# A change to a kernel

A Trainium2 kernel in Tile. Each change is traced through the code before it is run; then its result is given, and at the end why.

## The inputs

From the reference program:

~~~python
D_MODEL = 1024
BATCH = 1
SEQ = 256
DEPTH = 2
ATT_HEAD_DIM = 64
ATT_HEADS = D_MODEL // ATT_HEAD_DIM
ATT_WIDTH = ATT_HEADS * ATT_HEAD_DIM
ROT_DIM = ATT_HEAD_DIM // 4
ROPE_THETA = 500000.0
MOBA_BLOCK = 256
MOBA_TOPK = 3
MOBA_Q_CHUNK = 16
SSM_EXPAND = 2
D_INNER = SSM_EXPAND * D_MODEL
SSM_HEAD_DIM = 64
SSM_HEADS = D_INNER // SSM_HEAD_DIM
SSM_GROUPS = 8
SSM_STATE = 128
SSM_CONV = 4
SSM_CHUNK = 256
XBC_DIM = D_INNER + 2 * SSM_GROUPS * SSM_STATE
D_FF = 4 * D_MODEL
ALPHA = (2 * DEPTH) ** 0.25
BETA = (8 * DEPTH) ** -0.25
LN_EPS = 1e-5
RMS_EPS = 1e-5
IN_SPLITS = (ATT_WIDTH, ATT_WIDTH, ATT_WIDTH, D_INNER, XBC_DIM, SSM_HEADS, D_MODEL, D_MODEL)
IN_WIDTH = sum(IN_SPLITS)
kernel_name = 'moba_ssd_gated_hybrid_deepnorm'
_drawn_inputs = setup_inputs
def setup_inputs(seed: int = 0) -> dict:
    key = jax.random.key(seed)
    ks = jax.random.split(key, 20)
    f32 = jnp.float32
    def nrm(k, shape, scale):
        return jax.random.normal(k, shape, f32) * scale
    x = jax.random.normal(ks[0], (BATCH, SEQ, D_MODEL), f32)
    start = jax.random.randint(ks[1], (BATCH, 1), 0, 1024)
    positions = (start + jnp.arange(SEQ)[None, :]).astype(jnp.int32)
    ln1_g = 1.0 + nrm(ks[2], (DEPTH, D_MODEL), 0.02)
    ln1_b = nrm(ks[3], (DEPTH, D_MODEL), 0.02)
    w_in = nrm(ks[4], (DEPTH, D_MODEL, IN_WIDTH), D_MODEL ** -0.5)
    conv_w = nrm(ks[5], (DEPTH, SSM_CONV, XBC_DIM), SSM_CONV ** -0.5)
    conv_b = nrm(ks[6], (DEPTH, XBC_DIM), 0.01)
    u = jax.random.uniform(ks[7], (DEPTH, SSM_HEADS), f32)
    dt0 = jnp.exp(u * (math.log(0.1) - math.log(0.001)) + math.log(0.001))
    dt_bias = dt0 + jnp.log(-jnp.expm1(-dt0))
    a_log = jnp.log(jax.random.uniform(ks[8], (DEPTH, SSM_HEADS), f32, 1.0, 16.0))
    d_skip = 1.0 + nrm(ks[9], (DEPTH, SSM_HEADS), 0.1)
    ssm_norm_w = 1.0 + nrm(ks[10], (DEPTH, D_INNER), 0.02)
    w_attn_proj = nrm(ks[11], (DEPTH, ATT_WIDTH, D_MODEL), BETA * ATT_WIDTH ** -0.5)
    w_ssm_proj = nrm(ks[12], (DEPTH, D_INNER, D_MODEL), BETA * D_INNER ** -0.5)
    w_out = nrm(ks[13], (DEPTH, D_MODEL, D_MODEL), BETA * D_MODEL ** -0.5)
    ln2_g = 1.0 + nrm(ks[14], (DEPTH, D_MODEL), 0.02)
    ln2_b = nrm(ks[15], (DEPTH, D_MODEL), 0.02)
    w_up = nrm(ks[16], (DEPTH, D_MODEL, D_FF), D_MODEL ** -0.5)
    w_down = nrm(ks[17], (DEPTH, D_FF, D_MODEL), BETA * D_FF ** -0.5)
    return {'x': x, 'positions': positions, 'ln1_g': ln1_g, 'ln1_b': ln1_b, 'w_in': w_in,
            'conv_w': conv_w, 'conv_b': conv_b, 'dt_bias': dt_bias, 'a_log': a_log,
            'd_skip': d_skip, 'ssm_norm_w': ssm_norm_w, 'w_attn_proj': w_attn_proj,
            'w_ssm_proj': w_ssm_proj, 'w_out': w_out, 'ln2_g': ln2_g, 'ln2_b': ln2_b,
            'w_up': w_up, 'w_down': w_down}
def setup_inputs(seed=0):
    import zlib
    import numpy as np
    out = dict(_drawn_inputs(seed))
    spreads = {}
    factors = {'conv_b': 8.0, 'd_skip': 5.714, 'ssm_norm_w': 22.735, 'w_attn_proj': 3.102}
    for name, (base, spread) in spreads.items():
        noise = np.random.default_rng([zlib.crc32(name.encode()), seed]).standard_normal(out[name].shape)
        drawn = base * np.exp(spread * noise) if base else spread * noise
        out[name] = __import__('jax').numpy.asarray(drawn.astype(out[name].dtype))
    for name, factor in factors.items():
        out[name] = (out[name] * factor).astype(out[name].dtype)
    return out
~~~

## The kernel

This version passes the check below. Parts that the changes do not touch are left out, as marked.

~~~python
import math
from collections import defaultdict
from contextlib import ExitStack
import numpy as np
import concourse.bass as bass
import concourse.tile as tile
from concourse import mybir
from concourse._compat import with_exitstack
F32 = mybir.dt.float32
F32R = mybir.dt.float32r
I32 = mybir.dt.int32
AF = mybir.ActivationFunctionType
OP = mybir.AluOpType
D = 1024
S = 256
DEPTH = 2
ALPHA = float(np.float32((2 * DEPTH) ** 0.25))
EPS = 1e-5
# ... lines 19 to 36 stand in the diff
    rest = 2.0 * math.pi
    out = []
    for _ in range(n):
        if rest == 0.0:
            break
        e = math.floor(math.log2(abs(rest)))
        q = 2.0 ** (e - bits + 1)
        p = round(rest / q) * q
        out.append(p)
# ... lines 46 to 48 left out
def trunk(ctx: ExitStack, tc: tile.TileContext, x, xT, pos, w, pch, hp, lnp, out):
    nc = tc.nc
    PSUM = bass.MemoryType.PSUM
    consts = ctx.enter_context(tc.tile_pool(name="consts", bufs=1))
    sb = ctx.enter_context(tc.tile_pool(name="sb", bufs=1))
    ps = ctx.enter_context(tc.tile_pool(name="ps", bufs=1, space=PSUM))
    dram = ctx.enter_context(tc.tile_pool(name="dram", bufs=1, space=bass.MemoryType.DRAM))
    ctx.enter_context(tc.manual_schedule())
    slots = {}
# ... lines 58 to 61 left out
    W = {}
    def at(s, fn, *a, **k):
        steps[int(s)].append(lambda: fn(*a, **k))
    busy = set()
    def res(s):
        s = int(s)
        while s in busy:
            s += 1
        busy.add(s)
        return s
    def u_tile(name, dt=F32, shape=(128, 2, CHUNK)):
        return sb.tile(list(shape), dt, name=name, tag="u", bufs=U_BUFS)
    def new_acc(name):
        return ps.tile([128, CHUNK], F32, name=name, tag="acc", bufs=4)
    def new_yav(name):
        return ps.tile([128, CHUNK], F32, name=name, tag="yav", bufs=2)
    def new_tmp(name):
        return ps.tile([128, CHUNK], F32, name=name, tag="tmp", bufs=2)
    raws = {}
    def load_half(key):
        L, h = key
        raws[key] = u_tile(f"raw{L}_{h}", shape=(128, HALF))
        nc.sync.dma_start(out=raws[key], in_=w[L * HALVES + h])
    def high_half(key):
        L, h = key
        hi = u_tile(f"whi{L}_{h}", F32R, (128, HALF))
        nc.scalar.copy(out=hi, in_=raws[key])
        W[key] = hi
    def low_half(key):
        L, h = key
        lo = u_tile(f"wlo{L}_{h}", F32R, (128, HALF))
        nc.vector.tensor_tensor(out=lo, in0=raws.pop(key), in1=W[key].bitcast(F32), op=OP.subtract)
        W[key] = (W[key], lo)
    def need(L, h, s, early=None):
        low = s - LOW_AHEAD if early is None else early
        lows[low].append((L, h))
        highs[low - 2].append((L, h))
        loads[low - 2 - LOAD_AHEAD].append((L, h))
    def mm3(o, xh, xl, wh, wl, first, last):
        nc.tensor.matmul(o, xh, wh, start=first, stop=False)
        nc.tensor.matmul(o, xh, wl, start=False, stop=False)
        nc.tensor.matmul(o, xl, wh, start=False, stop=last)
    def cols(base, L, h0, src, alloc, nk=KD, outer_from=None, quiet=False):
        g = {}
        outer_from = nk if outer_from is None else outer_from
        def one(t, k):
            if "o" not in g:
                g["o"] = alloc()
            wh, wl = W[L, h0 + k // 2]
            c = (k % 2) * CHUNK
            xh, xl, kk = src(k)
            mm3(g["o"][t], xh[:, kk, t * 128:t * 128 + 128], xl[:, kk, t * 128:t * 128 + 128],
                wh[:, c:c + CHUNK], wl[:, c:c + CHUNK], k == 0, k == nk - 1)
        def slot(pairs):
            for t, k in pairs:
                one(t, k)
        s = base
        for k in range(0, outer_from):
            if k % 2 == 0:
                need(L, h0 + k // 2, s)
            slots[s] = (slot, [(0, k), (1, k)])
            s += 1
        for t in range(2):
            for k in range(outer_from, nk, 2):
                if t == 0:
                    need(L, h0 + k // 2, s, base - 12 + k if quiet else None)
                slots[s] = (slot, [(t, k), (t, k + 1)])
                s += 1
        return g
    def acc_pair(name):
        def f():
            f.tile = [new_acc(name + "a"), new_acc(name + "b")]
            return f.tile
        return f
    def yav_pair(name):
        return lambda: [new_yav(name + "a"), new_yav(name + "b")]
    def rows(base, L, h0, k0, accs, src, outer=False):
        def one(t, n, k):
            wh, wl = W[L, h0 + k - k0]
            xh, xl, kk = src(k)
            mm3(accs()[n, t], xh[:, kk, t * 128:t * 128 + 128], xl[:, kk, t * 128:t * 128 + 128],
                wh[:, n * CHUNK:n * CHUNK + CHUNK], wl[:, n * CHUNK:n * CHUNK + CHUNK], k == 0, k == KF - 1)
        def slot(todo):
            for a in todo:
                one(*a)
        if not outer:
            for i in range(4):
                need(L, h0 + i, base + 2 * i)
                for t in range(2):
                    slots[base + 2 * i + t] = (slot, [(t, 0, k0 + i), (t, 1, k0 + i)])
            return
        for i in range(4):
            need(L, h0 + i, base + i // 2)
        s = base
        for t in range(2):
            for n in range(2):
                for i in (0, 2):
                    slots[s] = (slot, [(t, n, k0 + i), (t, n, k0 + i + 1)])
                    s += 1
    ident = consts.tile([128, 128], F32, name="ident")
    nc.gpsimd.memset(ident, 0.0)
    nc.gpsimd.affine_select(out=ident, in_=ident, pattern=[[-1, 128]], compare_op=OP.not_equal,
# ... lines 164 to 171 stand in the diff
        for c in (0, 256):
            nc.gpsimd.affine_select(out=cmask[:, c:c + 128], in_=cmask[:, c:c + 128], pattern=[[1, 128]],
                                    compare_op=OP.is_ge, fill=0.0, base=0, channel_multiplier=-1)
# ... lines 175 to 180 stand in the diff
                sb.tile([128, KD, S], F32R, name=name + "l", tag="xl", bufs=1))
    X = {}
    X[0] = new_x("x0")
    xraw = {}
    def load_x(j):
        xraw[j] = u_tile(f"xraw{j}", shape=(128, 2, S))
        nc.sync.dma_start(out=xraw[j], in_=xT[:, 2 * j:2 * j + 2, :])
    def split_x(j):
        hi = X[0][0][:, 2 * j:2 * j + 2, :]
        nc.scalar.copy(out=hi, in_=xraw[j])
        nc.vector.tensor_tensor(out=X[0][1][:, 2 * j:2 * j + 2, :], in0=xraw[j], in1=hi.bitcast(F32),
                                op=OP.subtract)
    def load_x_tok():
        nc.gpsimd.dma_start(out=x_tok, in_=x.rearrange("(t p) d -> p t d", p=128))
    cos2 = consts.tile([128, 2, 16], F32, name="cos2")
    sin2 = consts.tile([128, 2, 16], F32, name="sin2")
    def rope_tables():
        posi = consts.tile([128, 2], I32, name="posi")
        nc.gpsimd.dma_start(out=posi, in_=pos)
        posf = consts.tile([128, 2], F32, name="posf")
# ... lines 201 to 222 left out
    def split_psum(s, hi, lo, src):
        nc.scalar.copy(out=hi, in_=src)
        if s is None:
            nc.vector.tensor_tensor(out=lo, in0=src, in1=hi.bitcast(F32), op=OP.subtract)
            return
        at(s, lambda: nc.vector.tensor_tensor(out=lo, in0=src, in1=hi.bitcast(F32), op=OP.subtract))
    def new_T(name):
        return (u_tile(name + "h", F32R, (128, 4, S)), u_tile(name + "l", F32R, (128, 4, S)))
    def transpose_half(s, dst, src, t, j, name):
        tp = new_tmp(name).rearrange("p (k s) -> p k s", k=4)
        for k in range(4):
            nc.tensor.transpose(tp[:, k, :], src[:, k * 128:k * 128 + 128], ident)
        split_psum(s, dst[0][:, j:j + 4, t * 128:t * 128 + 128], dst[1][:, j:j + 4, t * 128:t * 128 + 128], tp)
    def transpose_pair(src, c, name):
        tp = new_tmp(name).rearrange("p (k s) -> p k s", k=2)
        for k in range(2):
            for t in range(2):
                nc.tensor.transpose(tp[:, k, t * 128:t * 128 + 128],
                                    src[:, t, c + k * 128:c + k * 128 + 128], ident)
        return tp
    def rstd_of(dst, src, n):
        nc.gpsimd.tensor_tensor(out=dst, in0=src, in1=mhalf[:, 0:n], op=OP.pow)
    class Norm:
# ... lines 246 to 248 left out
        def part(self, t, n):
# ... lines 250 to 252 left out
            xs = x_tok[:, t, n * CHUNK:n * CHUNK + CHUNK]
# ... lines 254 to 256 left out
        def scale(self, t):
# ... lines 258 to 261 left out
            for n in range(2):
                xs = x_tok[:, t, n * CHUNK:n * CHUNK + CHUNK]
                nc.vector.scalar_tensor_tensor(out=xs, in0=xs, scalar=mv[:, 0:1], in1=gb[n][:, 0, :],
                                               op0=OP.subtract, op1=OP.mult)
                nc.vector.scalar_tensor_tensor(out=xs, in0=xs, scalar=mv[:, 3:4], in1=gb[n][:, 1, :],
                                               op0=OP.mult, op1=OP.add)
                if self.final:
                    eng = nc.sync if n == 0 else nc.scalar
                    eng.dma_start(out=out[t * 128:t * 128 + 128, n * CHUNK:n * CHUNK + CHUNK], in_=xs)
        def turn(self, t, n):
            transpose_half(None, X[self.xn], x_tok[:, t, n * CHUNK:n * CHUNK + CHUNK], t, 4 * n,
                           f"{self.name}x{t}{n}")
    def load_ln(dst, L, which):
        for n in range(2):
            g = u_tile(f"ln{L}{which}{n}")
            for j in range(2):
                nc.gpsimd.dma_start(out=g[:, j, :], in_=_bcast_rows(
                    lnp, ((L * 2 + which) * 2 + j) * D + n * CHUNK, CHUNK))
            dst.append(g)
    def plan_layer(L):
        B = L * SLOTS
        P = {}
# ... lines 284 to 302 stand in the diff
            gemm_ct(P["dtp"][:, 0:S], 4, half)
        def dt_evac():
            P["dtc"] = sb.tile([32, S], F32, name=f"dtc{L}", tag="csT", bufs=2)
            nc.scalar.copy(out=P["dtc"], in_=P["dtp"][0:32, 0:S])
        def dt_tok():
            dtp = new_tmp(f"dtt{L}")
            for t in range(2):
                nc.tensor.transpose(dtp[:, t * 32:t * 32 + 32], P["dtc"][:, t * 128:t * 128 + 128],
                                    ident[0:32, 0:32])
            P["dtp"] = dtp
        def dt_softplus():
            hpt, dtp = P["hp"], P["dtp"]
            aneg = sb.tile([128, 32], F32, name=f"aneg{L}", tag="aneg", bufs=1)
            dt = sb.tile([128, 2, 32], F32, name=f"dt{L}", tag="dt", bufs=2)
            dw = sb.tile([128, 4, 64], F32, name=f"dw{L}", tag="dw", bufs=1)
            P["dt"] = dt
            dt2 = dt.rearrange("p t h -> p (t h)")
            nc.vector.tensor_tensor(out=dt, in0=dtp[:, 0:64].rearrange("p (t h) -> p t h", t=2),
                                    in1=hpt[:, 0, :].unsqueeze(1).to_broadcast([128, 2, 32]), op=OP.add)
            nc.vector.scalar_tensor_tensor(out=dw[:, 0, :], in0=dt2, scalar=-1.0, in1=dt2, op0=OP.mult, op1=OP.min)
# ... lines 323 to 339 left out
        def dt_sums():
# ... lines 341 to 347 left out
            P["csd"] = dram.tile([32, S], F32, name=f"csd{L}", tag="csd", bufs=2)
# ... lines 349 to 358 left out
        for half in range(2):
# ... lines 360 to 367 left out
        cacc, c4s = {}, {}
# ... lines 369 to 372 left out
        def conv_taps(i, first):
            if i % 4 == 0 and first:
                c4s[i // 4] = u_tile(f"cv{L}_{i // 4}", shape=(128, 4, S))
            pc, c, o = P["pc"], c4s[i // 4][:, i % 4, :], cacc[i][:, 0:S]
# ... lines 377 to 386 left out
        xs_t, cbm = {}, {}
        def xs_turn(b, t):
            if t == 0:
                xs_t[b] = u_tile(f"xs{L}{b}")
            tp = new_tmp(f"xtp{L}{b}{t}")
            for i in range(4):
                nc.tensor.transpose(tp[:, i * 128:i * 128 + 128], c4s[b][:, i, t * 128:t * 128 + 128], ident)
            nc.scalar.copy(out=xs_t[b][:, t, :], in_=tp)
        def cb_make(g):
            c4 = c4s[4 + g // 2]
            bt, ct = c4[:, 2 * (g % 2), :], c4[:, 2 * (g % 2) + 1, :]
            cp = new_tmp(f"cbp{L}{g}")
            nc.tensor.matmul(cp[:, 0:256], bt[:, 0:128], ct, start=True, stop=True)
            nc.tensor.matmul(cp[:, 256:384], bt[:, 128:256], ct[:, 128:256], start=True, stop=True)
            cbm[g] = sb.tile([128, 384], F32, name=f"cb{L}{g}", tag="cb", bufs=8)
            nc.vector.tensor_tensor(out=cbm[g], in0=cp[:, 0:384], in1=cmask, op=OP.mult)
        for i in range(32):
            need(L, 5 + i, XB + 2 * i)
            for half in range(2):
                slots[XB + 2 * i + half] = (conv_slot, i, half)
            at(XB + 2 * i + 2, conv_taps, i, True)
            at(XB + 2 * i + 3, conv_taps, i, False)
        for b in range(8):
            r = XB + 8 * b + 8
            at(r + 3, conv_silu, b)
            for j in range(2):
# ... lines 413 to 429 stand in the diff
            for t in range(2):
                nc.scalar.copy(out=tk[:, t, :], in_=f.tile[t])
        def qk_rope(which, c):
            tk = T[which + "s", c]
            rt = sb.tile([128, 2, 8, 16], F32, name=f"{which}r{L}{c}", tag="rope", bufs=1)
            t4 = tk.rearrange("p t (h d) -> p t h d", h=8)
            for o in range(2):
                nc.vector.tensor_tensor(
                    out=rt[:, :, :, 8 * o:8 * o + 8], in0=t4[:, :, :, 8 - 8 * o:16 - 8 * o],
                    in1=sin2[:, :, 8 * o:8 * o + 8].unsqueeze(2).to_broadcast([128, 2, 8, 8]), op=OP.mult)
            a = t4[:, :, :, 0:16]
            nc.vector.tensor_tensor(out=a, in0=a, in1=cos2.unsqueeze(2).to_broadcast([128, 2, 8, 16]), op=OP.mult)
            nc.vector.tensor_tensor(out=a, in0=a, in1=rt, op=OP.add)
        def qk_turn(which, c, j):
            if j == 0:
                T[which, c] = u_tile(f"{which}T{L}{c}", shape=(128, 4, S))
            tp = transpose_pair(T[which + "s", c], 256 * j, f"{which}tp{L}{c}{j}")
            eng = nc.scalar.copy if j == 0 else nc.vector.tensor_copy
            eng(out=T[which, c][:, 2 * j:2 * j + 2, :], in_=tp)
        def v_evac(c, f):
            T["v", c] = u_tile(f"v{L}{c}")
            for t in range(2):
# ... lines 452 to 535 stand in the diff
            E["pb", p] = sb.tile([128, 2, S], F32, name=f"pb{L}_{p}", tag="pb", bufs=3)
            nc.sync.dma_start(out=E["pb", p].rearrange("p i s -> p (i s)"),
                              in_=P["csd"][2 * p:2 * p + 2, :].rearrange("h s -> (h s)").partition_broadcast(128))
        def ss_seg(p):
            pb = E.pop(("pb", p))
            e = sb.tile([128, 2, 384], F32, name=f"ev{L}_{p}", tag="e3", bufs=2)
            cst = P["cst"]
            for i in range(2):
                h = 2 * p + i
                for t in range(2):
                    nc.vector.tensor_scalar(out=e[:, i, 256 * t:256 + 128 * t], in0=pb[:, i, 128 * t:256],
                                            scalar1=cst[:, t, h:h + 1], scalar2=0.0,
                                            op0=OP.subtract, op1=OP.min)
            E[p] = e
        def ss_exp(p):
            nc.scalar.activation(E[p], E[p], AF.Exp)
        def ss_mask(p):
            e, dt, cb = E[p], P["dt"], cbm[p // 2]
            for i in range(2):
                h = 2 * p + i
                for t in range(2):
                    r = slice(256 * t, 256 + 128 * t)
                    nc.vector.scalar_tensor_tensor(out=e[:, i, r], in0=e[:, i, r], scalar=dt[:, t, h:h + 1],
                                                   in1=cb[:, r], op0=OP.mult, op1=OP.mult)
# ... lines 560 to 622 stand in the diff
            at(s, ss_seg, p)
            at(s + 1, ss_exp, p)
            at(s + 3, ss_mask, p)
# ... lines 626 to 679 stand in the diff
            f = acc_pair(f"acc_o{L}{n}")
            fo.append(f)
            cols(B + 226 + 8 * n, L, 113 + 4 * n, lambda k: (*mT[k // 4], k % 4), f, outer_from=0)
        nm1 = Norm(f"la{L}", lambda n, t: fo[n].tile[t], lambda: gb1, 2 * L + 1, False)
        def new_x_at(i):
            X[i] = new_x(f"x{i}")
        at(B + 230, new_x_at, 2 * L + 1)
        at(B + 231, nm1.part, 0, 0)
        at(B + 234, nm1.part, 1, 0)
        for t in range(2):
            e = B + 238 + 4 * t
            at(e, nm1.part, t, 1)
            at(e, nm1.scale, t)
            at(e + 3, nm1.turn, t, 0)
            at(e + 4, nm1.turn, t, 1)
            busy.update((e + 3, e + 4))
        M = B + 242
        hT, hr = {}, {}
        msrc = lambda k: (X[2 * L + 1][0], X[2 * L + 1][1], k)
        def up_relu(c, t, o):
            if t == 0:
                hr[c] = u_tile(f"rl{L}{c}")
            nc.scalar.activation(hr[c][:, t, :], o, AF.Relu)
        def up_square(c, t):
            r = hr[c][:, t, :]
            nc.vector.tensor_tensor(out=r, in0=r, in1=r, op=OP.mult)
        def up_turn(s, t):
            if t == 0:
                hT[0] = new_T(f"hT{L}0")
            transpose_half(s, hT[0], hr[0][:, t, :], t, 0, f"hTt{L}{t}")
        g = cols(M, L, 121, msrc, yav_pair(f"up{L}0"), outer_from=0, quiet=True)
        for t in range(2):
            at(M + 8 + t, lambda t=t: up_relu(0, t, g["o"][t]))
            at(M + 10 + t, up_square, 0, t)
            r = res(M + 12 + t)
            at(r, up_turn, r + 1, t)
        ub = {}
        def up_slot(c, i, half):
# ... lines 718 to 724 stand in the diff
            nc.scalar.copy(out=hT[c][0][:, 2 * j:2 * j + 2, :], in_=hr[c][:, j, :].rearrange("p (k s) -> p k s", k=2))
        def up_low(c, j):
            nc.vector.tensor_tensor(out=hT[c][1][:, 2 * j:2 * j + 2, :],
                                    in0=hr[c][:, j, :].rearrange("p (k s) -> p k s", k=2),
                                    in1=hT[c][0][:, 2 * j:2 * j + 2, :].bitcast(F32), op=OP.subtract)
        for c in range(1, 8):
            base = M + 8 + 16 * (c - 1)
            for i in range(4):
                need(L, 125 + 8 * (c - 1) + i, base + 2 * i)
                for half in range(2):
                    slots[base + 2 * i + half] = (up_slot, c, i, half)
            for j in range(2):
                e = base + 4 + 4 * j
# ... lines 738 to 771 left out
    for L in range(DEPTH):
# ... lines 773 to 782 left out
    for d in (highs, lows):
        first = d.pop(-3)
        for j, key in enumerate(first):
            d[-3 + j].insert(0, key)
    for s in range(START, DEPTH * SLOTS + 10):
# ... lines 788 to 794 left out
            load_half(key)
        if s in slots:
            fn, *a = slots[s]
            fn(*a)
def _cols(m, c0, n):
    kb = m.shape[0] // 256
    a = m[:, c0:c0 + n * CHUNK].reshape(kb, 2, 128, n, CHUNK)
    return a.transpose(3, 0, 2, 1, 4).reshape(n * kb, 128, HALF)
# ... lines 803 to 809 stand in the diff
    X = 5120
    order = [128 * i for i in range(16)]
    for g in range(8):
# ... lines 813 to 831 stand in the diff
        for c in range(7):
            halves.append(_tiles(up, [(c + 1) * CHUNK + 128 * i for i in range(4)]))
            halves.append(down[4 * c:4 * c + 4])
# ... lines 835 to 842 stand in the diff
        "x": x,
        "xT": x.T.reshape(KD, 128, S).transpose(1, 0, 2),
        "pos": f["positions"].reshape(2, 128).T,
        "w": np.concatenate(halves, axis=0),
        "pch": np.stack(pch),
        "hp": np.stack(hp),
        "lnp": np.stack(lnp),
    }
def kernel(**inputs):
# ... lines 852 to 855 left out
    for name, a in _layout(inputs).items():
        a = np.ascontiguousarray(a)
        arrays[f"in_{name}_dram"] = a
        args.append(nc.dram_tensor(f"in_{name}_dram", a.shape, mybir.dt.from_np(a.dtype), kind="ExternalInput").ap())
    args.append(nc.dram_tensor("out_0_dram", (S, D), F32, kind="ExternalOutput").ap())
# ... lines 861 to 864 left out
~~~

## The check

Each version is built for the chip and then run in the instruction-level simulator with its race detector on. The run must end, and the outputs must be finite and agree with the reference within bounds. A version can fail by a data race, a semaphore race, a deadlock, NaN or inf, wrong values, a read of memory that it has not written, or a refusal by the build. The simulator fills memory that was never written with NaN and refuses most reads of bytes that still belong to an earlier tile. Tile gives a tile its slot at its first write; tiles of one tag take their slots in the order in which the code first writes them, while other ready work may be reordered; a deadlock over slots is found when the kernel is built. The race detector takes semaphore waits and drains, with what follows from them, as order. Queue order serves between TensorE's matmuls and transposes, except in the row-tile case below; on another engine it does not order a compute instruction's write after an earlier compute instruction's read, whatever the distance. It also counts as data races, when nothing orders them, two engines on one PSUM bank and 32-partition quadrant, reads included; two matmuls from different row tiles of one tiling mode into one bank and quadrant; and two Pool instructions in which different Q7 cores both read or both write the same 16 partitions, the cores being counted from each operand's start partition. A wait on an engine's compute instruction covers its earlier compute instructions. Most reads of SBUF or PSUM bytes last written under another tensor's name are refused, padding included.

## Change 1, to the kernel above

~~~diff
--- before.py
+++ after.py
@@ -19,18 +19,18 @@
 NEG = -1.0e30
 KD = D // 128
 CHUNK = 512
-NP = 32 * 5 + 16
+NP = 32 * 5 + 16 + 16
 HALVES = 185
 HALF = 1024
 KF = 32
 SLOTS = 370
-U_BUFS = 33
+U_BUFS = 31
 Y_BUFS = 4
 LOAD_AHEAD = 8
 LOW_AHEAD = 4
 START = -10
-AT0, AT_STRIDE = 102, 4.4
-SS0, SS_STRIDE = 80, 7.0
+AT0 = (95, 106, 117, 128, 139, 149, 159, 168)
+SS0, SS_STRIDE = 72, 6.9
 def _bcast_rows(ap, offset, n):
     return bass.AP(tensor=ap.tensor, offset=ap.offset + offset, ap=[[0, 128], [1, n]])
 def _two_pi_pieces(n, bits):
@@ -164,8 +164,8 @@
                             fill=1.0, base=0, channel_multiplier=1)
     cmask = consts.tile([128, 384], F32, name="cmask")
     amask = consts.tile([128, 384], F32, name="amask")
-    mhalf = consts.tile([128, 8], F32, name="mhalf")
-    junk = consts.tile([128, 256], F32, name="junk")
+    mhalf = consts.tile([128, S], F32, name="mhalf")
+    ones = consts.tile([128, 128], F32R, name="ones")
     def late_consts():
         nc.gpsimd.memset(cmask, 1.0)
         nc.gpsimd.memset(amask, 0.0)
@@ -175,6 +175,7 @@
             nc.gpsimd.affine_select(out=amask[:, c:c + 128], in_=amask[:, c:c + 128], pattern=[[-1, 128]],
                                     compare_op=OP.is_ge, fill=NEG, base=0, channel_multiplier=1)
         nc.gpsimd.memset(mhalf, -0.5)
+        nc.vector.tensor_scalar(out=ones, in0=mhalf[:, 0:128], scalar1=-2.0, scalar2=None, op0=OP.mult)
     x_tok = consts.tile([128, 2, D], F32, name="x_tok")
     def new_x(name):
         return (sb.tile([128, KD, S], F32R, name=name + "h", tag="xh", bufs=1),
@@ -284,19 +285,22 @@
         def load_params():
             P["pc"] = sb.tile([128, NP], F32, name=f"pc{L}", tag="pc", bufs=2)
             nc.gpsimd.dma_start(out=P["pc"], in_=pch[L])
-            P["hp"] = sb.tile([128, 3, 32], F32, name=f"hpt{L}", tag="hpt", bufs=2)
-            nc.gpsimd.dma_start(out=P["hp"], in_=bass.AP(tensor=hp.tensor, offset=hp.offset + L * 96,
-                                                         ap=[[0, 128], [32, 3], [1, 32]]))
+            P["hp"] = sb.tile([128, 2, 32], F32, name=f"hpt{L}", tag="hpt", bufs=2)
+            nc.gpsimd.dma_start(out=P["hp"], in_=bass.AP(tensor=hp.tensor, offset=hp.offset + L * 64,
+                                                         ap=[[0, 128], [32, 2], [1, 32]]))
         at(B - 40 if L else START, load_params)
         xsrc = lambda k: (X[2 * L][0], X[2 * L][1], k)
-        def gemm_ct(o, h, half, xs=None):
+        def gemm_ct(o, h, half, src=None, k0=None, nh=1):
             wh, wl = W[L, h]
-            xh, xl = xs or X[2 * L]
-            for k in range(4 * half, 4 * half + 4):
-                a, b = wh[:, k * 128:k * 128 + 128], wl[:, k * 128:k * 128 + 128]
-                nc.tensor.matmul(o, a, xh[:, k, :], start=(k == 0), stop=False)
-                nc.tensor.matmul(o, a, xl[:, k, :], start=False, stop=False)
-                nc.tensor.matmul(o, b, xh[:, k, :], start=False, stop=(k == KD - 1))
+            src = src or xsrc
+            k0 = 4 * half if k0 is None else k0
+            for i in range(4):
+                k, c = k0 + i, (4 * half + i) * 128
+                xh, xl, kk = src(k)
+                a, b = wh[:, c:c + 128], wl[:, c:c + 128]
+                nc.tensor.matmul(o, a, xh[:, kk, :], start=(k == 0), stop=False)
+                nc.tensor.matmul(o, a, xl[:, kk, :], start=False, stop=False)
+                nc.tensor.matmul(o, b, xh[:, kk, :], start=False, stop=(k == 8 * nh - 1))
         def dt_slot(half):
             if half == 0:
                 P["dtp"] = new_acc(f"dtp{L}")
@@ -413,17 +417,7 @@
                 if b < 4:
                     at(res(r + 6 + j), xs_turn, b, j)
                 else:
-                    at(res(r + 5 + j), cb_make, 2 * (b - 4) + j)
-        zs = {}
-        def z_evac(c, f):
-            zs[c] = u_tile(f"z{L}{c}")
-            for t in range(2):
-                nc.scalar.activation(zs[c][:, t, :], f.tile[t], AF.Silu)
-        for c in range(4):
-            base, h0 = ((B, 0), (B + 122, 61), (B + 130, 65), (B + 138, 69))[c]
-            f = acc_pair(f"acc_z{L}{c}")
-            cols(base, L, h0, xsrc, f, outer_from=0 if (c == 0 and L) else None, quiet=True)
-            at(base + 8, z_evac, c, f)
+                    at(res(r + 6 + j), cb_make, 2 * (b - 4) + j)
         T = {}
         def qk_evac(which, c, f):
             tk = T[which + "s", c] = u_tile(f"{which}s{L}{c}")
@@ -452,84 +446,110 @@
                 nc.scalar.copy(out=T["v", c][:, t, :], in_=f.tile[t])
         for c in range(2):
             for i, which in enumerate("qkv"):
-                base = B + 74 + 24 * c + 8 * i
+                j = 3 * c + i
+                base = B + 74 + 8 * (j - 1) if j else B
                 f = acc_pair(f"acc_{which}{L}{c}")
-                cols(base, L, 37 + 12 * c + 4 * i, xsrc, f)
+                cols(base, L, 37 + 4 * (j - 1) if j else 0, xsrc, f,
+                     outer_from=0 if (j == 0 and L) else None, quiet=True)
                 if which == "v":
                     at(base + 8, v_evac, c, f)
                 else:
+                    late = 14 if (j == 0 and not L) else 0
                     at(base + 8, qk_evac, which, c, f)
-                    at(base + 9, qk_rope, which, c)
-                    at(res(base + 11), qk_turn, which, c, 0)
-                    at(res(base + 12), qk_turn, which, c, 1)
+                    at(base + 9 + late, qk_rope, which, c)
+                    at(res(base + 13 + late), qk_turn, which, c, 0)
+                    at(res(base + 14 + late), qk_turn, which, c, 1)
+        def ct_bank(base, h0, c0, c1, name, src, nh=1):
+            g = {}
+            def slot(c, half):
+                if c == c0 and half == 0:
+                    g["o"] = new_acc(f"acc_{name}{L}_{c}")
+                o = g["o"][:, (c - c0) * S:(c - c0) * S + S]
+                gemm_ct(o, h0 + nh * c + half // 2, half % 2, src, 4 * half, nh)
+            for c in range(c0, c1):
+                for half in range(2 * nh):
+                    s = base + 2 * nh * c + half
+                    if half % 2 == 0:
+                        need(L, h0 + nh * c + half // 2, s)
+                    slots[s] = (slot, c, half)
+            return g
+        zs, ga, gs = {}, {}, {}
+        def act_evac(d, b, banks, func, name):
+            d[b] = u_tile(f"{name}{L}{b}", shape=(128, 4, S))
+            for j in range(2):
+                nc.scalar.activation(d[b][:, 2 * j:2 * j + 2, :].rearrange("p k s -> p (k s)"), banks[j]["o"], func)
+        for d, name, base, h0, n, func in ((zs, "z", B + 114, 57, 4, AF.Silu), (ga, "ga", B + 146, 73, 2, AF.Sigmoid),
+                                           (gs, "gs", B + 162, 81, 2, AF.Sigmoid)):
+            for b in range(n):
+                banks = [ct_bank(base, h0, 4 * b + 2 * j, 4 * b + 2 * j + 2, name, None) for j in range(2)]
+                at(base + 8 * b + 8, act_evac, d, b, banks, func, name)
         G = {}
         attT = {}
         def at_scores(h):
-            g = h // 4
-            if h % 4 == 0:
-                G[g] = dict(rs=sb.tile([128, 2, 4], F32, name=f"rs{L}{g}", tag="rs", bufs=2),
-                            nm=sb.tile([128, 2, 4], F32, name=f"nm{L}{g}", tag="nm", bufs=2))
             c, p0, hh = h // 8, 64 * (h % 2), h % 8
             qh, kh = T["q", c][p0:p0 + 64, hh // 2, :], T["k", c][p0:p0 + 64, hh // 2, :]
             sp = new_tmp(f"sp{L}_{h}")
             nc.tensor.matmul(sp[:, 0:128], qh[:, 0:128], kh[:, 0:128], start=True, stop=True)
             nc.tensor.matmul(sp[:, 128:384], qh[:, 128:256], kh, start=True, stop=True)
-            e = sb.tile([128, 384], F32, name=f"pe{L}_{h}", tag="e15", bufs=2)
-            j = h % 4
+            e = sb.tile([128, 384], F32, name=f"pe{L}_{h}", tag="e15", bufs=3)
+            nm = sb.tile([128, 6], F32, name=f"nm{L}_{h}", tag="nm", bufs=3)
             for t, (a, b) in enumerate(((0, 128), (128, 384))):
                 nc.vector.tensor_tensor_reduce(out=e[:, a:b], in0=sp[:, a:b], in1=amask[:, a:b], scale=-0.125,
-                                               scalar=3.0e38, op0=OP.add, op1=OP.min,
-                                               accum_out=G[g]["nm"][:, t, j:j + 1])
-            G[g]["e", j] = e
+                                               scalar=3.0e38, op0=OP.add, op1=OP.min, accum_out=nm[:, t:t + 1])
+            G["e", h], G["nm", h] = e, nm
         def at_exp(h):
-            g, j = h // 4, h % 4
-            e = G[g]["e", j]
+            e, nm = G["e", h], G["nm", h]
             for t, (a, b) in enumerate(((0, 128), (128, 384))):
-                nc.scalar.activation(e[:, a:b], e[:, a:b], AF.Exp, scale=-1.0, bias=G[g]["nm"][:, t, j:j + 1],
-                                     accum_out=G[g]["rs"][:, t, j:j + 1])
+                nc.scalar.activation(e[:, a:b], e[:, a:b], AF.Exp, scale=-1.0, bias=nm[:, t:t + 1],
+                                     accum_out=nm[:, 2 + t:3 + t])
+        def at_norm(h):
+            e, nm = G["e", h], G.pop(("nm", h))
+            nc.vector.reciprocal(out=nm[:, 4:6], in_=nm[:, 2:4])
+            for t, (a, b) in enumerate(((0, 128), (128, 384))):
+                nc.vector.tensor_scalar(out=e[:, a:b], in0=e[:, a:b], scalar1=nm[:, 4 + t:5 + t], scalar2=None,
+                                        op0=OP.mult)
         def at_turn(h):
-            g, j = h // 4, h % 4
-            e = G[g].pop(("e", j))
+            e = G.pop(("e", h))
             tp = new_tmp(f"pt{L}_{h}")
             for i in range(3):
                 nc.tensor.transpose(tp[:, i * 128:i * 128 + 128], e[:, i * 128:i * 128 + 128], ident)
             pt = sb.tile([128, 384], F32, name=f"pts{L}_{h}", tag="pt", bufs=2)
             nc.scalar.copy(out=pt, in_=tp[:, 0:384])
-            G[g]["pt", j] = pt
-        def at_av(h):
-            g, j = h // 4, h % 4
-            if j == 0:
-                G[g]["av"] = new_yav(f"av{L}{g}").rearrange("p (t d) -> p t d", t=2)
-            av, pt, v = G[g]["av"], G[g].pop(("pt", j)), T["v", h // 8]
-            o, hs = slice(j * 64, j * 64 + 64), slice((h % 8) * 64, (h % 8) * 64 + 64)
-            nc.tensor.matmul(av[:, 0, o], pt[:, 0:128], v[:, 0, hs], start=True, stop=True)
-            nc.tensor.matmul(av[:, 1, o], pt[:, 128:256], v[:, 0, hs], start=True, stop=False)
-            nc.tensor.matmul(av[:, 1, o], pt[:, 256:384], v[:, 1, hs], start=False, stop=True)
-        def at_norm(g):
-            ri = sb.tile([128, 2, 4], F32, name=f"ri{L}{g}", tag="ri", bufs=2)
-            nc.vector.reciprocal(out=ri, in_=G[g]["rs"])
-            a = sb.tile([128, 2, 256], F32, name=f"at{L}{g}", tag="y", bufs=Y_BUFS)
-            nc.vector.tensor_tensor(out=a.rearrange("p t (h d) -> p t h d", h=4),
-                                    in0=G[g]["av"].rearrange("p t (h d) -> p t h d", h=4),
-                                    in1=ri.unsqueeze(3).to_broadcast([128, 2, 4, 64]), op=OP.mult)
-            G[g]["a"] = a
+            G["pt", h] = pt
+        def at_av(p):
+            g = p // 2
+            if p % 2 == 0:
+                G["av", g] = new_yav(f"av{L}{g}").rearrange("p (k s) -> p k s", k=2)
+            av = G["av", g][:, p % 2, :]
+            for t, (a, b) in enumerate(((0, 256), (256, 384))):
+                for i in range(2):
+                    h = 2 * p + i
+                    hs = slice((h % 8) * 64, (h % 8) * 64 + 64)
+                    nc.tensor.matmul(av[64 * i:64 * i + 64, 128 * t:256], T["v", h // 8][:, t, hs],
+                                     G["pt", h][:, a:b], start=(t == 0), stop=(t == 1))
+            for i in range(2):
+                G.pop(("pt", 2 * p + i))
         def at_out(s, g):
             if g % 2 == 0:
                 attT[g // 2] = new_T(f"attT{L}{g // 2}")
-            tp = transpose_pair(G[g]["a"], 0, f"attp{L}{g}")
             r = slice(2 * (g % 2), 2 * (g % 2) + 2)
-            split_psum(s, attT[g // 2][0][:, r, :], attT[g // 2][1][:, r, :], tp)
-        for h in range(16):
-            s = res(B + AT0 + AT_STRIDE * h)
-            at(s, at_scores, h)
-            at(s + 1, at_exp, h)
-            s = res(s + 3)
-            at(s, at_turn, h)
-            at(s + 2, at_av, h)
-            if h % 4 == 3:
-                at(s + 3, at_norm, h // 4)
-                s = res(s + 5)
-                at(s, at_out, s + 1, h // 4)
+            split_psum(s, attT[g // 2][0][:, r, :], attT[g // 2][1][:, r, :], G.pop(("av", g)))
+        for p in range(8):
+            s = B + AT0[p]
+            for h in (2 * p, 2 * p + 1):
+                s = res(s)
+                at(s, at_scores, h)
+                at(s + 1, at_exp, h)
+                at(s + 2, at_norm, h)
+                s += 1
+            s += 1
+            for h in (2 * p, 2 * p + 1):
+                s = res(s)
+                at(s, at_turn, h)
+                s += 1
+            at(s + 1, at_av, p)
+            if p % 2 == 1:
+                at(s + 2, at_out, s + 3, p // 2)
         E = {}
         yT = {}
         def ss_load(p):
@@ -560,63 +580,64 @@
         def ss_y(p):
             g = p // 2
             if p % 2 == 0:
-                E["yp", g] = new_yav(f"yp{L}{g}").rearrange("p (t d) -> p t d", t=2)
-            yp, e, xt = E["yp", g], E.pop(p), xs_t[p // 4]
-            for i in range(2):
-                o = slice((2 * (p % 2) + i) * 64, (2 * (p % 2) + i) * 64 + 64)
-                hs = slice((2 * (p % 4) + i) * 64, (2 * (p % 4) + i) * 64 + 64)
-                nc.tensor.matmul(yp[:, 0, o], e[:, i, 0:128], xt[:, 0, hs], start=True, stop=True)
-                nc.tensor.matmul(yp[:, 1, o], e[:, i, 128:256], xt[:, 0, hs], start=True, stop=False)
-                nc.tensor.matmul(yp[:, 1, o], e[:, i, 256:384], xt[:, 1, hs], start=False, stop=True)
-        def ss_skip(g):
-            y = sb.tile([128, 2, 256], F32, name=f"y{L}{g}", tag="y", bufs=Y_BUFS)
-            o = 256 * (g % 2)
-            nc.vector.tensor_tensor(out=y.rearrange("p t (h d) -> p t h d", h=4),
-                                    in0=xs_t[g // 2][:, :, o:o + 256].rearrange("p t (h d) -> p t h d", h=4),
-                                    in1=P["hp"][:, 2, 4 * g:4 * g + 4].unsqueeze(1).unsqueeze(3)
-                                    .to_broadcast([128, 2, 4, 64]), op=OP.mult)
+                E["yp", g] = new_yav(f"yp{L}{g}").rearrange("p (k s) -> p k s", k=2)
+            yp, e, xt = E["yp", g][:, p % 2, :], E.pop(p), xs_t[p // 4]
+            for t in range(2):
+                for i in range(2):
+                    hs = slice((2 * (p % 4) + i) * 64, (2 * (p % 4) + i) * 64 + 64)
+                    nc.tensor.matmul(yp[64 * i:64 * i + 64, 128 * t:256], xt[:, t, hs],
+                                     e[:, i, 256 * t:256 + 128 * t], start=(t == 0), stop=(t == 1))
+        def ss_sum(g):
+            y = sb.tile([128, 2, S], F32, name=f"y{L}{g}", tag="y", bufs=Y_BUFS)
+            yp = E.pop(("yp", g))
+            for k in range(2):
+                ct = 2 * g + k
+                nc.vector.scalar_tensor_tensor(out=y[:, k, :], in0=c4s[ct // 4][:, ct % 4, :],
+                                               scalar=P["pc"][:, 176 + ct:177 + ct], in1=yp[:, k, :],
+                                               op0=OP.mult, op1=OP.add)
             E["y", g] = y
-        def ss_sum(g):
-            y = E["y", g]
-            nc.vector.tensor_tensor(out=y, in0=E["yp", g], in1=y, op=OP.add)
         def ss_gate(g):
             y = E["y", g]
-            o = 256 * (g % 2)
-            nc.vector.tensor_tensor(out=y, in0=y, in1=zs[g // 2][:, :, o:o + 256], op=OP.mult)
+            k = 2 * (g % 2)
+            nc.vector.tensor_tensor(out=y, in0=y, in1=zs[g // 2][:, k:k + 2, :], op=OP.mult)
         def ss_square(g):
-            y = E["y", g]
-            sq = sb.tile([128, 2, 2], F32, name=f"sq{L}{g}", tag="sq", bufs=2)
-            for t in range(2):
-                nc.scalar.activation(junk, y[:, t, :], AF.Square, accum_out=sq[:, 0, t:t + 1])
-            E["sq", g] = sq
-        def ss_norm(g):
-            y, sq = E["y", g], E["sq", g]
-            nc.vector.tensor_scalar(out=sq[:, 0, :], in0=sq[:, 0, :], scalar1=1.0 / 256.0, scalar2=EPS,
-                                    op0=OP.mult, op1=OP.add)
-            rstd_of(sq[:, 1, :], sq[:, 0, :], 2)
+            E["sq", g] = sb.tile([128, 2, S], F32, name=f"sq{L}{g}", tag="sq", bufs=1)
+            nc.scalar.activation(E["sq", g], E["y", g], AF.Square)
+        def ss_add(g):
+            sq = E["sq", g]
+            nc.vector.tensor_tensor(out=sq[:, 0, :], in0=sq[:, 0, :], in1=sq[:, 1, :], op=OP.add)
+        def ss_sq_high(g):
+            E["sh", g] = sb.tile([128, 2, S], F32R, name=f"sh{L}{g}", tag="sh", bufs=1)
+            nc.scalar.copy(out=E["sh", g][:, 0, :], in_=E["sq", g][:, 0, :])
+        def ss_sq_low(g):
+            sh = E["sh", g]
+            nc.vector.tensor_tensor(out=sh[:, 1, :], in0=E.pop(("sq", g))[:, 0, :], in1=sh[:, 0, :].bitcast(F32),
+                                    op=OP.subtract)
+        def ss_mean(g):
+            tp = new_tmp(f"sqp{L}{g}")
+            sh = E.pop(("sh", g))
+            for j in range(2):
+                nc.tensor.matmul(tp[:, 0:S], ones, sh[:, j, :], start=(j == 0), stop=(j == 1))
+            r = sb.tile([128, S], F32, name=f"rs{L}{g}", tag="rs", bufs=1)
+            nc.vector.tensor_scalar(out=r, in0=tp[:, 0:S], scalar1=1.0 / 256.0, scalar2=EPS, op0=OP.mult, op1=OP.add)
+            rstd_of(r, r, S)
+            E["rs", g] = r
         def ss_scale(g):
-            y, sq = E["y", g], E["sq", g]
-            for t in range(2):
-                nc.vector.tensor_scalar(out=y[:, t, :], in0=y[:, t, :], scalar1=sq[:, 1, t:t + 1], scalar2=None,
-                                        op0=OP.mult)
-        def ss_out(g):
+            y, r = E["y", g], E.pop(("rs", g))
+            for k in range(2):
+                ct = 2 * g + k
+                nc.vector.scalar_tensor_tensor(out=y[:, k, :], in0=y[:, k, :],
+                                               scalar=P["pc"][:, 160 + ct:161 + ct], in1=r,
+                                               op0=OP.mult, op1=OP.mult)
+        def ss_high(g):
             if g % 2 == 0:
                 yT[g // 2] = new_T(f"yT{L}{g // 2}")
-            tp = transpose_pair(E["y", g], 0, f"yTt{L}{g}")
-            hi, lo = yT[g // 2]
-            for k in range(2):
-                kk = 2 * (g % 2) + k
-                wn = P["pc"][:, 160 + 2 * g + k:161 + 2 * g + k]
-                nc.scalar.activation(hi[:, kk, :], tp[:, k, :], AF.Copy, scale=wn)
-            E["tp", g] = tp
+            k = 2 * (g % 2)
+            nc.scalar.copy(out=yT[g // 2][0][:, k:k + 2, :], in_=E["y", g])
         def ss_low(g):
-            tp = E["tp", g]
-            hi, lo = yT[g // 2]
-            for k in range(2):
-                kk = 2 * (g % 2) + k
-                wn = P["pc"][:, 160 + 2 * g + k:161 + 2 * g + k]
-                nc.vector.scalar_tensor_tensor(out=lo[:, kk, :], in0=tp[:, k, :], scalar=wn,
-                                               in1=hi[:, kk, :].bitcast(F32), op0=OP.mult, op1=OP.subtract)
+            k = 2 * (g % 2)
+            hi, lo = (a[:, k:k + 2, :] for a in yT[g // 2])
+            nc.vector.tensor_tensor(out=lo, in0=E.pop(("y", g)), in1=hi.bitcast(F32), op=OP.subtract)
         for p in range(16):
             s = int(B + SS0 + SS_STRIDE * p)
             at(s - 12, ss_load, p)
@@ -626,54 +647,40 @@
             at(s + 5, ss_y, p)
             if p % 2 == 1:
                 g = p // 2
-                zr = B + (8, 130, 138, 146)[g // 2] + 2
-                at(s + 4, ss_skip, g)
                 at(s + 6, ss_sum, g)
-                s = max(s + 7, zr)
-                at(s, ss_gate, g)
-                at(s + 1, ss_square, g)
-                at(s + 2, ss_norm, g)
-                at(s + 4, ss_scale, g)
-                s = res(s + 6)
-                at(s, ss_out, g)
-                at(s + 1, ss_low, g)
-        ga, gs, mT = {}, {}, {}
+                s = max(s + 7, B + 114 + 8 * (g // 2) + 10)
+                for i, step in enumerate((ss_gate, ss_square, ss_add, ss_sq_high, ss_sq_low)):
+                    at(s + i, step, g)
+                s = res(s + 5)
+                at(s, ss_mean, g)
+                at(s + 2, ss_scale, g)
+                at(s + 3, ss_high, g)
+                at(s + 4, ss_low, g)
+        mT, mb = {}, {}
         gb1, gb2 = [], []
-        def gate_evac(d, n, f, name):
-            d[n] = u_tile(f"{name}{L}{n}")
-            for t in range(2):
-                nc.scalar.activation(d[n][:, t, :], f.tile[t], AF.Sigmoid)
-        for d, name, base, h0 in ((ga, "ga", B + 146, 73), (gs, "gs", B + 162, 81)):
-            for n in range(2):
-                f = acc_pair(f"acc_{name}{L}{n}")
-                cols(base + 8 * n, L, h0 + 4 * n, xsrc, f)
-                at(base + 8 * n + 8, gate_evac, d, n, f, name)
-        def ap_evac(n, f):
-            for t in range(2):
-                nc.vector.tensor_tensor(out=ga[n][:, t, :], in0=f.tile[t], in1=ga[n][:, t, :], op=OP.mult)
-        for n in range(2):
-            f = acc_pair(f"acc_ap{L}{n}")
-            cols(B + 178 + 8 * n, L, 89 + 4 * n, lambda k: (*attT[k // 4], k % 4), f)
-            at(B + 186 + 8 * n, ap_evac, n, f)
-        def merge(n, t, f):
-            if n not in mT:
-                mT[n] = new_T(f"mT{L}{n}")
-            m = gs[n][:, t, :]
-            nc.vector.tensor_tensor(out=m, in0=f.tile[t], in1=m, op=OP.mult)
-            nc.vector.tensor_tensor(out=m, in0=m, in1=ga[n][:, t, :], op=OP.add)
-        def merge_turn(s, n, t):
-            transpose_half(s, mT[n], gs[n][:, t, :], t, 0, f"mtp{L}{t}{n}")
-        for n in range(2):
-            f = acc_pair(f"acc_sp{L}{n}")
-            base = B + 194 + 16 * n
-            cols(base, L, 97 + 8 * n, lambda k: (*yT[k // 4], k % 4), f, nk=16,
-                 outer_from=8 if n else None)
-            for t in range(2):
-                r = base + 16 + t * 2 if n == 0 else base + 12 + 4 * t
-                at(r, merge, n, t, f)
-                r = r + 2
-                busy.add(r)
-                at(r, merge_turn, r, n, t)
+        def ap_evac(c, g):
+            a = ga[c // 4][:, c % 4:c % 4 + 2, :].rearrange("p k s -> p (k s)")
+            nc.vector.tensor_tensor(out=a, in0=g["o"], in1=a, op=OP.mult)
+        for c in range(0, 8, 2):
+            g = ct_bank(B + 178, 89, c, c + 2, "ap", lambda k: (*attT[k // 4], k % 4))
+            at(B + 178 + 2 * c + 4, ap_evac, c, g)
+        def merge(c, g):
+            m = gs[c // 4][:, c % 4, :]
+            nc.vector.tensor_tensor(out=m, in0=g["o"][:, 0:S], in1=m, op=OP.mult)
+            nc.vector.tensor_tensor(out=m, in0=m, in1=ga[c // 4][:, c % 4, :], op=OP.add)
+        def merge_high(c):
+            if c % 4 == 0:
+                mT[c // 4] = new_T(f"mT{L}{c // 4}")
+            nc.scalar.copy(out=mT[c // 4][0][:, c % 4, :], in_=gs[c // 4][:, c % 4, :])
+        def merge_low(c):
+            hi, lo = (a[:, c % 4, :] for a in mT[c // 4])
+            nc.vector.tensor_tensor(out=lo, in0=gs[c // 4][:, c % 4, :], in1=hi.bitcast(F32), op=OP.subtract)
+        for c in range(8):
+            g = ct_bank(B + 194, 97, c, c + 1, "sp", lambda k: (*yT[k // 4], k % 4), nh=2)
+            r = B + 194 + 4 * c + 4
+            at(r, merge, c, g)
+            at(r + (c < 7), merge_high, c)
+            at(r + 1 + (c < 7), merge_low, c)
         at(B + 202, load_ln, gb1, L, 0)
         fo = []
         for n in range(2):
@@ -718,7 +725,7 @@
             if half == 0 and i % 2 == 0:
                 ub[c, i // 2] = new_yav(f"up{L}{c}{i}")
             o = ub[c, i // 2][:, (i % 2) * S:(i % 2) * S + S]
-            gemm_ct(o, 125 + 8 * (c - 1) + i, half, X[2 * L + 1])
+            gemm_ct(o, 125 + 8 * (c - 1) + i, half, msrc)
         def up_high(c, j):
             if j == 0:
                 hT[c] = new_T(f"hT{L}{c}")
@@ -803,7 +810,8 @@
 def _rows(m):
     return m.reshape(-1, 128, D)
 def _tiles(m, starts):
-    return np.stack([m[:, a:a + 128].reshape(KD, 128, 128).transpose(1, 0, 2).reshape(128, HALF) for a in starts])
+    out = [m[:, a:a + 128].reshape(-1, KD, 128, 128).transpose(0, 2, 1, 3).reshape(-1, 128, HALF) for a in starts]
+    return np.concatenate(out)
 def _layout(inputs):
     f = {k: np.asarray(v) for k, v in inputs.items()}
     halves, pch, hp, lnp = [], [], [], []
@@ -813,19 +821,17 @@
         order += [2048 + 128 * g, 3072 + 128 * g]
     for L in range(DEPTH):
         wi = f["w_in"][L]
-        halves.append(_cols(wi, 3072, 1))
+        halves.append(_cols(wi, 0, 1))
         wdt = np.zeros((D, 128), wi.dtype)
         wdt[:, 0:32] = wi[:, 9216:9248]
         halves.append(_tiles(wdt, [0]))
-        halves.append(_tiles(wi, [X + o for o in order]))
-        for c in range(2):
-            for s in range(3):
-                halves.append(_cols(wi, s * D + c * CHUNK, 1))
-        halves.append(_cols(wi, 3072 + CHUNK, 3))
-        halves.append(_cols(wi, 9248, 2))
-        halves.append(_cols(wi, 10272, 2))
-        halves.append(_cols(f["w_attn_proj"][L], 0, 2))
-        halves.append(_cols(f["w_ssm_proj"][L], 0, 2))
+        halves.append(_tiles(wi[:, X:], order))
+        for o in (1024, 2048, 512, 1536, 2560):
+            halves.append(_cols(wi, o, 1))
+        halves.append(_tiles(wi, range(3072, 5120, 128)))
+        halves.append(_tiles(wi, range(9248, 11296, 128)))
+        halves.append(_tiles(f["w_attn_proj"][L], range(0, D, 128)))
+        halves.append(_tiles(f["w_ssm_proj"][L], range(0, D, 128)))
         halves.append(_cols(f["w_out"][L], 0, 2))
         up, down = f["w_up"][L], _rows(f["w_down"][L])
         halves.append(_cols(up, 0, 1))
@@ -835,8 +841,9 @@
         halves.append(down[28:32])
         cw = np.concatenate([f["conv_w"][L], f["conv_b"][L][None]], axis=0).T
         cp = np.stack([cw[o:o + 128] for o in order], axis=1).reshape(128, 160)
-        pch.append(np.concatenate([cp, f["ssm_norm_w"][L].reshape(16, 128).T], axis=1))
-        hp.append(np.stack([f["dt_bias"][L], f["a_log"][L], f["d_skip"][L]]))
+        pch.append(np.concatenate([cp, f["ssm_norm_w"][L].reshape(16, 128).T,
+                                   np.repeat(f["d_skip"][L], 64).reshape(16, 128).T], axis=1))
+        hp.append(np.stack([f["dt_bias"][L], f["a_log"][L]]))
         lnp.append(np.stack([f["ln1_g"][L], f["ln1_b"][L], f["ln2_g"][L], f["ln2_b"][L]]))
     x = f["x"].reshape(S, D)
     return {
~~~

### Trace

1. Hunks in order.
   - Constants: `NP` 176→192, `U_BUFS` 33→31, new `AT0` and `SS0`/`SS_STRIDE`.
   - Consts: `mhalf` widened to 256, `junk` dropped, `ones` F32R added.
   - `load_params`: `hp` is two rows, and the skip moves to `pc` columns 176..191.
   - `gemm_ct` takes `src`, `k0`, `nh`.
   - q/k/v: q0 at B, the others at B+74 onward.
   - `ct_bank`: z, ga, gs, ap, sp become channel-major in tag `acc`.
   - Attention: per-head `nm`, `e15` of 3, `at_av` on 64-partition halves of a `yav` bank.
   - SSM: channel-major `y`; `sq`, `sh`, `rs` each with bufs=1.
   - Merge without transposes; `up_slot` passes `msrc`.
   - Layout: new weight order.

2. Weight indices. q0 takes halves 0-3, dt 4, conv 5-36, five column blocks 37-56, z 57-72, ga 73-80, gs 81-88, ap 89-96. `w_ssm_proj` has 2048 rows, so each tile gives two halves: 97-112. Output begins at 113, as `113 + 4 * n` says. Column offsets 1024, 2048, 512, 1536, 2560 match `j = 3 * c + i` for j=1..5. `c = (4 * half + i) * 128` with `half % 2` stays within 1024, and `k == 8 * nh - 1` closes at k=15 for sp. The indices agree.

3. Is `at_av` correct in PSUM? Block 0 of `pt` is k0×q0, block 1 k0×q1, block 2 k1×q1. For t=0, columns 0:256 start the group; for t=1, columns 128:256 add `pt[:, 256:384]`. The i=0 and i=1 outputs lie in partitions 0-63 and 64-127, hence different quadrants. The Trainium skill's PSUM page says a starting matmul clears bits over its bank and the quadrants written, so neither clears the other's. The odd pair starts only after the even pair has closed, and data survive a clear. K is 128, so these are column tiles, not row tiles. `ss_y` has the same form, with `e[:, i, 256:384]` for t=1. Correct.

4. Data of the SSM chain. `ct = 2 * g + k` equals p, the channel block of heads 2p and 2p+1; `np.repeat(d_skip, 64)` puts each head's skip on its 64 partitions. `zs[g // 2][:, k:k + 2, :]` picks the same blocks. `ones` is −0.5·−2 = 1, and both `sh` halves are written before `ss_mean`: `[:, 0]` by ACT, `[:, 1]` by DVE. The sum over 256 channels is exactly one group. Pow runs on Pool between SBUF operands, all from partition 0. Legal and initialised, given that `late_consts` runs early; its call is in lines left out.

5. SBUF bytes per partition. mhalf +992, junk to ones −512, pc +128, hpt −256, e15 +1536, nm about +32, rs +960, ri −64, sq +2016, sh +2048: about +6880. U_BUFS gives back 8192. The total shrinks by about 1.3 KB, so space holds.

6. Attention order. For p=0 without bumps: scores at 95 and 96, exp 96 and 97, norm 97 and 98, turns 98 and 99, av 101. A bump by `res` only delays, and each turn stays behind its norm. Three `e15` slots hold two heads, and two `pt` slots are freed at av before the next pair's turns near 109. The last pair: 168 onward, out near 175, ap at 178. `yav` holds at most one av and one yp at a time. This drains.

7. Do the single-buffer tags `sq`, `sh`, `rs` survive the SSM schedule? For p=1, `s = int(B + 72 + 6.9)` = B+78; then `max(s + 7, B + 114 + 8 * (g // 2) + 10)` = max(85, 124) = 124. For p=3, s = 92, max(99, 124) = 124. So g=0 and g=1 get the same slot. For p=5 and p=7, max(113, 132) and max(127, 132) are both 132: a second collision. g=4..7 are at 141, 154, 168, 182, apart.

8. Run slot 124 by hand. At 125 the list holds `ss_square(0)` then `ss_square(1)`, both ACT activations. The second first-writes `sq` under bufs=1, so it needs the release of sq 0, whose last reader is `ss_sq_low(0)` at 128 on DVE. That reads `sh`, written by `ss_sq_high(0)` at 127, `nc.scalar.copy`, which stands on ACT behind `ss_square(1)`. In code order ACT waits for DVE, and DVE waits for a later ACT instruction: a cycle.

9. Again in `rs`: `ss_mean(0)` is at the first free slot from 129, `ss_scale(0)` two later. `ss_mean(1)` takes the next free slot; if that is 130 it first-writes `rs` on DVE while the releasing `ss_scale(0)` is later on the same DVE. A second cycle of the same kind.

10. Can reordering open it? `ss_add(0)`, `ss_sq_high(0)` and `ss_sq_low(0)` are independent of group 1, so a scheduler that lets ready work pass the blocked square would drain this. But the body runs under `ctx.enter_context(tc.manual_schedule())`, and the hand slotting of every step points to emission order being kept. What that context permits is not printed, so this remains the main uncertainty.

11. Does tag `u` have room? Near slot 178: one c4s, one xs, one zs, two ga, two gs, four attT, eight yT make 19. The weight stream holds about 12 (five raw, four high, three low). That is 31 of 31, with the order inside a slot in lines left out. The conv tiles now live until `ss_sum`, which brings it to this edge; not shown to overflow.

12. Tail. `merge_low` of c=7 is at 227, and `cols` at 226 reads k=6,7 only at 229. `yT` is complete near 191, sp starts at 194. Both are in order.

13. Weighing: the arithmetic and layout look right. The fault met first is the pair of groups sharing slot 124 with one `sq` buffer, certain if emission order is kept, and found when the kernel is built. The `rs` collision and the full `u` tag point the same way. The forecast is a deadlock, with a pass if ready work may overtake.

Verdict before the run: it deadlocks (chance of passing: 33 in 100).

### Result

The version deadlocked.

~~~text
DeadlockException: Deadlock detected!
Tile sq01_2450 (needed by I-2451, InstActivation from kernel.py::605) is waiting for a slot of tag 'sq' of pool 'sb' (bufs=1); all of that tag's slots are held by sq00_2448.
If the tiles on a line above must be live at the same time, raise bufs= for their tag or give some of them another tag.
  line 868, in kernel: with tile.TileContext(nc) as tc:
~~~

## Trying a fix

Steps 7 and 8 found this: `sq01` at I-2451 (`ss_square`, line 605) waits on `sq00_2448`, the only `sq` slot. The second group of each pair must start after the first group's `ss_sq_low`. Staggering it four slots also separates `sh` and `rs` without more buffers.

~~~diff
--- before.py
+++ after.py
@@ -649,5 +649,5 @@
                 g = p // 2
                 at(s + 6, ss_sum, g)
-                s = max(s + 7, B + 114 + 8 * (g // 2) + 10)
+                s = max(s + 7, B + 114 + 8 * (g // 2) + 10 + 4 * (g % 2))
                 for i, step in enumerate((ss_gate, ss_square, ss_add, ss_sq_high, ss_sq_low)):
                     at(s + i, step, g)
~~~

Groups start at 124, 128, 132, 136, 141, 154, 168 and 182. Each square follows the previous `ss_sq_low`, and the first means fall at 130, 133, 137, 141 and 146, behind the previous scales, so `sh` and `rs` serve too. SBUF is unchanged, and the four `y` slots suffice. Gates hold `zs` tiles four slots longer where tag `u` has room. The remaining risk is the full `u` tag near 178 or 222. Chance of passing: 72 in 100.

The patched version passed the check.

The run confirms that the stagger cures the fault; on a chip the patched version was not run. It starts groups 1 and 3 four slots later and keeps every buffer count. "must start after" is too strong: group 1 starts at 128, in the slot of `ss_sq_low(0)`, and its square at 129 has to follow. The forecast's "where tag `u` has room" and its risk near 222 rest on left-out lines and are guesses.

## Why change 1 failed

The deciding rule is that a bufs=1 tile must meet its last reader before the next first write in emitted order, when the engine of that write has still to run, after it, the reader itself or work which the reader needs. It comes from the code (`bufs=1`, `manual_schedule()`) and the message. In the original kernel `sq` had bufs=2, and its groups 2 and 3 came at 132 and 136.

On a chip. The build stops while the instructions are being ordered, so no program exists and nothing reaches a chip.

The trace in hindsight. The forecast was right. Steps 7 and 8 decided it, and the slots of step 7 recount correctly. Step 5 is false in one term: with the 32-byte padding that its `nm` figure implies, "sq +2016" is +1984, so the growth is 6848, still below 8192. The result settles step 10's doubt: later ready work did not overtake the blocked square. Step 9's second cycle does not arise for groups 0 and 1: the attention loop is planned first and its pair 3 takes 128 and 129, so `ss_mean(0)` cannot stand at 129 nor `ss_mean(1)` at 130. By the printed `res` calls they stand at 130 and 133, with `ss_scale(0)` at 132 between them, and the patched version leaves them there. Groups 2 and 3 would have met that `rs` cycle, with means at 137 and 138 and `ss_scale(2)` at 139, but the build stopped earlier; the patch moves `ss_mean(3)` to 141, so its pass does not test that cycle alone. Step 11 rested on left-out lines and an estimated weight stream; the patched version passes with `U_BUFS = 31`. Step 4's early `late_consts` call also rested on left-out lines.

To carry over. When a change gives hand-slotted steps a tag with n buffers, compute every group's slot after each `max` and `res`. Where a tile's first write is emitted before the last readers of the tiles that hold all n slots of its tag, check that, for at least one of those readers, the engine of that write has nothing left to run on which that reader depends, through data or queue order, the reader itself included. A floor shared by two groups can put both in one slot.
